# A change to a kernel

A Trainium2 kernel in raw Bass. Each change is traced through the code before it is run; then its result is given, and at the end why.

## The inputs

From the reference program:

~~~python
D_MODEL = 1024
BATCH = 1
SEQ = 512
DEPTH = 2
N_META = 16
BLOCK = 128
WINDOW = 128
ROPE_THETA = 10000.0
EPS = 1e-6
NEG = -1e30
SWA_HEADS = 8
SWA_KV_HEADS = 2
SWA_HEAD_DIM = 64
SWA_GROUP = SWA_HEADS // SWA_KV_HEADS
MLA_HEADS = 8
MLA_Q_RANK = 256
MLA_KV_RANK = 128
MLA_NOPE_DIM = 64
MLA_ROPE_DIM = 32
MLA_V_DIM = 64
MLA_QK_DIM = MLA_NOPE_DIM + MLA_ROPE_DIM
SWA_Q_W = SWA_HEADS * SWA_HEAD_DIM
SWA_KV_W = SWA_KV_HEADS * SWA_HEAD_DIM
MLA_OUT_W = MLA_HEADS * MLA_V_DIM
MIX_W = SWA_Q_W + MLA_OUT_W
IN_W = SWA_Q_W + 2 * SWA_KV_W + MLA_Q_RANK + MLA_KV_RANK + MLA_ROPE_DIM
D_FF = -(-8 * D_MODEL // (3 * 256)) * 256
kernel_name = "hymba_swa_sink_mla_hybrid"
_drawn_inputs = setup_inputs
def setup_inputs(seed: int = 0) -> dict:
    key = jax.random.key(seed)
    ks = jax.random.split(key, 20)
    f32 = jnp.float32
    nrm = lambda k, shape, scale: jax.random.normal(k, shape, f32) * scale
    gain = lambda k, shape: 1.0 + 0.02 * jax.random.normal(k, shape, f32)
    return {
        "x": nrm(ks[0], (BATCH, SEQ, D_MODEL), 1.0),
        "meta_tokens": nrm(ks[1], (N_META, D_MODEL), 1.0),
        "attn_norm": gain(ks[2], (DEPTH, D_MODEL)),
        "w_in": nrm(ks[3], (DEPTH, D_MODEL, IN_W), D_MODEL ** -0.5),
        "q_norm": gain(ks[4], (DEPTH, MLA_Q_RANK)),
        "w_q_up": nrm(ks[5], (DEPTH, MLA_Q_RANK, MLA_HEADS * MLA_QK_DIM), MLA_Q_RANK ** -0.5),
        "kv_norm": gain(ks[6], (DEPTH, MLA_KV_RANK)),
        "w_kv_up": nrm(ks[7], (DEPTH, MLA_KV_RANK, MLA_HEADS * (MLA_NOPE_DIM + MLA_V_DIM)),
                        MLA_KV_RANK ** -0.5),
        "sinks": nrm(ks[8], (DEPTH, SWA_HEADS), 1.0),
        "out_norm_swa": gain(ks[9], (DEPTH, SWA_Q_W)),
        "out_norm_mla": gain(ks[10], (DEPTH, MLA_OUT_W)),
        "w_o": nrm(ks[11], (DEPTH, MIX_W, D_MODEL), MIX_W ** -0.5),
        "ffn_norm": gain(ks[12], (DEPTH, D_MODEL)),
        "w_gate": nrm(ks[13], (DEPTH, D_MODEL, D_FF), D_MODEL ** -0.5),
        "w_up": nrm(ks[14], (DEPTH, D_MODEL, D_FF), D_MODEL ** -0.5),
        "w_down": nrm(ks[15], (DEPTH, D_FF, D_MODEL), D_FF ** -0.5),
        "final_norm": gain(ks[16], (D_MODEL,)),
    }
def setup_inputs(seed=0):
    import zlib
    import numpy as np
    out = dict(_drawn_inputs(seed))
    spreads = {}
    factors = {'q_norm': 5.653,
     'kv_norm': 2.779,
     'sinks': 3.827,
     'out_norm_swa': 3.731,
     'out_norm_mla': 3.743,
     'ffn_norm': 4.056,
     'final_norm': 2.84}
    for name, (base, spread) in spreads.items():
        noise = np.random.default_rng([zlib.crc32(name.encode()), seed]).standard_normal(out[name].shape)
        drawn = base * np.exp(spread * noise) if base else spread * noise
        out[name] = __import__('jax').numpy.asarray(drawn.astype(out[name].dtype))
    for name, factor in factors.items():
        out[name] = (out[name] * factor).astype(out[name].dtype)
    return out
~~~

## The kernel

This version passes the check below. Parts that the changes do not touch are left out, as marked.

~~~python
from contextlib import ExitStack
import numpy as np
import concourse.bass as bass
from concourse import mybir
F32 = mybir.dt.float32
F32R = mybir.dt.float32r
ALU = mybir.AluOpType
ACT = mybir.ActivationFunctionType
AX = mybir.AxisListType
P = 128
D_MODEL = 1024
DEPTH = 2
# ... lines 13 to 28 left out
KT = D_MODEL // P
FT = D_FF // P
UNIT = KT * P
CHUNK = T // 2
U_IN, U_KV, U_Q, U_O, U_GU, U_DOWN = 0, 10, 11, 13, 21, 21 + 2 * FT
# ... lines 34 to 36 left out
RAW, SPLIT = 4, 2
O_UNITS = [(0, 0), (2, 0), (0, 1), (2, 1), (4, 0), (6, 0), (4, 1), (6, 1)]
# ... lines 39 to 50 left out
A_D = A_F + 2 * FT + 1
# ... lines 52 to 55 left out
C_ID, C_ONES, C_SEL, C_MASK, C_COS, C_SIN, C_TBL = 0, 128, 256, 320, 576, 576 + T, 576 + 2 * T
# ... lines 57 to 59 left out
def build(nc, xT, consts, gains, w_in, w_kv, w_q, w_o, w_gate, w_up, w_down, out):
    ctx = ExitStack()
    with ctx:
        base = nc.sbuf_base
        at = [-(-base // 64) * 64]
        def place(name, shape, dt=F32, offset=None):
            size = 4 * int(np.prod(shape[1:]))
            if offset is None:
                offset = at[0]
                at[0] += -(-size // 32) * 32
            return nc.alloc_sbuf_tensor_at(name, shape, dt, offset=offset)
        def sem(name):
            return ctx.enter_context(nc.semaphore(name))
# ... lines 73 to 75 left out
        raw = place("raw", [P, RAW, UNIT])
        w_hi = place("w_hi", [P, SPLIT, UNIT], F32R)
        w_lo = place("w_lo", [P, SPLIT, UNIT], F32R)
# ... lines 79 to 121 left out
        rot_a = place("rot_a", [P, T])
        rot_b = place("rot_b", [P, T])
        mix_lo_a = place("mix_lo_a", [P, 4, T], F32R, offset=z + 2048)
        gate = place("gate", [P, 2, T], offset=z)
        up = place("up", [P, 2, T], offset=z + 8 * T)
        neg_max = place("neg_max", [P, S_RING])
        row_sum = place("row_sum", [P, S_RING])
        inv_sum = place("inv_sum", [P, S_RING])
        ms = place("ms", [N_META, HEADS, N_META + 1], offset=z)
        mrow = place("mrow", [N_META, 3, HEADS], offset=z + 640)
        mpT = place("mpT", [N_META, HEADS * N_META], offset=z + 768)
        assert at[0] <= nc.sbuf_usable_end, (at[0], nc.sbuf_usable_end)
        kr_t, kr_sum = rot_a, tbl_r[0:64, :]
        first_sq = q_mla
        final = place("final", [P, KT, SEQ], offset=x0)
        ident = cst[:, C_ID:C_ID + P]
        ones = cst[:, C_ONES:C_ONES + P]
        sel = cst[0:64, C_SEL:C_SEL + 64]
        cos_t = cst[:, C_COS:C_COS + T]
        sin_t = cst[:, C_SIN:C_SIN + T]
        tbl = cst[:, C_TBL:C_TBL + T]
        ps = ctx.enter_context(nc.psum_tensor("ps", [P, 8, 512], F32))
        consts_landed = sem("consts_landed")
        h_landed = [sem(f"h_landed{k}") for k in range(KT)]
        raw_landed = [sem(f"raw_landed{k}") for k in range(RAW)]
        hi_ready = sem("hi_ready")
        lo_ready = sem("lo_ready")
        o_half_used = sem("o_half_used")
        unit_used = sem("unit_used")
        acc_ready = sem("acc_ready")
        drained = sem("drained")
        masks_ready = sem("masks_ready")
# ... lines 154 to 192 left out
        def acc0(L):
            return L * ACCS
# ... lines 195 to 200 left out
        def stat_acc(L, k):
            names = {ST_ATTN: "S1", ST_KV: "Skv", ST_Q: "Sq"}
            if L == DEPTH:
                return acc0(DEPTH)
            return acc0(L) + (PROJ.index(names[k]) if k in names else A_G + k - ST_SWA if k < ST_FFN else A_F + 1)
# ... lines 206 to 208 left out
        def wait_used(eng, n, it=0):
            L, r = divmod(n, UNITS)
            if r >= U_DOWN:
                m, x = divmod(r - U_DOWN, 4)
                if x < 3:
                    eng.wait_ge(unit_used, it * 3 + (3 * (KT * L + m) + x + 1))
                else:
                    eng.wait_ge(acc_ready, it + (acc0(L) + A_D + m + 1))
# ... lines 217 to 220 left out
            elif r >= U_O:
                m0, half = O_UNITS[r - U_O]
                if not half:
# ... lines 224 to 229 left out
            eng.wait_ge(acc_ready, it * 4 + (acc0(L) + a + 1))
        def first(L):
            return 0 if L < DEPTH - 1 else N_META
        def chunks(L):
            return [(0, CHUNK), (CHUNK, CHUNK)] if L < DEPTH - 1 else [(N_META, SEQ)]
        def acc_view(slot, L, lo=0, hi=P):
            if slot == "pT":
                return ps[lo:hi, PT_BANK:PT_BANK + 2, 0:CHUNK] if L < DEPTH - 1 else ps[lo:hi, PT_BANK, 0:SEQ]
            if L < DEPTH - 1:
                return ps[lo:hi, 2 * slot:2 * slot + 2, 0:CHUNK]
            return ps[lo:hi, 2 * slot, 0:SEQ]
        def tok_view(tile, L):
            if L < DEPTH - 1:
                return tile.rearrange("p (c n) -> p c n", c=2)
            return tile[:, N_META:T]
        def f32(ap):
            return ap.bitcast(F32)
        def drain_rank(name):
            return DRAIN.index(name) + 1
        def attn_blocks():
            for g in range(2):
                for p in range(4):
                    for half in range(2):
                        head = p + 4 * half if g == 0 else 2 * p + half
                        for b in range(NB):
                            yield g, head, b, p, half
        BLOCKS = list(attn_blocks())
        GB = len(BLOCKS) // 2
        def due(i, lag):
            return [x for x in (i - lag - 1, i - lag)
                    if 0 <= x < len(BLOCKS) and i == x + lag + (x < GB)]
        def key_range(g, b):
            diag = N_META + P * b
            if g == 0 and b:
                return diag - P, 2 * P, [b - 1, b], False
            return 0, diag + P, list(range(b + 1)), True
        def s_bank(g, b):
            return b if g == 0 else (4, 0, 1, 3)[b]
# ... lines 268 to 271 left out
        def turned(U, x, w=1):
            g, _, b, _, _ = BLOCKS[U % len(BLOCKS)]
# ... lines 274 to 279 left out
        def mix_tile(part, t):
            if t < 4:
                return (mix_hi_a if part == "hi" else mix_lo_a)[:, t, :]
            return (mix_hi_b if part == "hi" else mix_lo_b)[:, t - 4, :]
        def mix_part(dve, L, t, f):
            dve.wait_ge(mixh_ready, L * KT + t + 1)
            dve.tensor_tensor(mix_tile("lo", t)[:, f:], oT[:, t, f:], f32(mix_tile("hi", t)[:, f:]), ALU.subtract)\
               .then_inc(mix_ready, 1)
        def ffn_u(dve, u_part, L, m, f):
            g = L * G_LAYER + G_FFN + m
            dve.wait_ge(drained, acc0(L) + A_O + m + 1)
# ... lines 291 to 293 left out
        def _(sp):
            def load(n, src, width=UNIT, it=0):
                slot = n % RAW
                if n >= RAW:
                    sp.wait_ge(lo_ready, it * 4 + (n - RAW + 1))
                sp.dma_start(raw[:, slot, 0:width], src).then_inc(raw_landed[slot], 16)
            for k in range(KT):
                if k == 0:
                    sp.dma_start(gn[:, :], gains).then_inc(consts_landed, 16)
                sp.dma_start(h[:, k, :], xT[k]).then_inc(h_landed[k], 16)
                if k in (1, 4):
                    n = 0 if k == 1 else 1
                    load(n, w_in[0, n])
            sp.dma_start(cst[:, :], consts).then_inc(consts_landed, 16)
            for L in range(DEPTH):
                n0 = unit0(L)
                for j in range(2 if L == 0 else 0, 10):
                    load(n0 + j, w_in[L, j])
                load(n0 + U_KV, w_kv[L])
                for j in range(2):
                    load(n0 + U_Q + j, w_q[L, j])
                for j in range(KT):
                    load(n0 + U_O + j, w_o[L, j])
                with sp.Fori(0, FT // 2) as i:
                    for c in range(4):
                        w = w_gate if c % 2 == 0 else w_up
                        load(n0 + U_GU + c, w[L, i * 2 + c // 2], it=i)
                with sp.Fori(0, KT) as i:
                    for c, (k0, kn) in enumerate(zip(DOWN_AT, DOWN_PARTS)):
                        load(n0 + U_DOWN + c, w_down[L, i, :, k0 * P:(k0 + kn) * P], kn * P, it=i)
            for m in range(KT):
                sp.wait_ge(final_ready, m + 1)
                sp.dma_start(out[m], final[:, m, :]).then_inc(stored, 16)
            sp.wait_ge(stored, 16 * KT)
        @block.gpsimd
        def _(pool):
# ... lines 330 to 339 left out
            def product(f, L, par, step=0):
                pool.wait_ge(silu_done, step + (L * FT + f + 1))
                pool.wait_ge(drained, step * 2 + (acc0(L) + A_F + 2 * f + 3))
# ... lines 343 to 346 left out
            for L in range(DEPTH):
# ... lines 348 to 361 left out
        def _(act):
            def hi(n, width=UNIT, it=0):
                act.wait_ge(raw_landed[n % RAW], it * 16 + 16 * (n // RAW + 1))
                if n >= SPLIT:
                    wait_used(act, n - SPLIT, it)
                act.activation(w_hi[:, n % SPLIT, 0:width], raw[:, n % RAW, 0:width], ACT.Copy)\
                   .then_inc(hi_ready, 1)
# ... lines 369 to 373 left out
            def gained(m, gain, f):
                act.activation(u_hi[:, m, f:], h[:, m, f:], ACT.Copy, scale=gain).then_inc(uh_ready, 1)
            def root(L, k, dst, f=0):
                act.wait_ge(var_ready, stat(L, k) + 1)
                act.activation(dst[:, f:], var[:, f:], ACT.Sqrt).then_inc(r_ready, 1)
            def latent_squares(L, j, k, jj):
                act.wait_ge(drained, acc0(L) + drain_rank(["kva", "qa0", "qa1"][j]))
                square(c_raw[:, j, :], L, k, jj)
            def latent_hi(L, j):
                act.wait_ge(latent_ready, 3 * L + j + 1)
                act.activation(c_hi[:, j, :], c_raw[:, j, :], ACT.Copy).then_inc(ch_ready, 1)
            def rotary_keys(L, j):
                act.wait_ge(drained, acc0(L) + drain_rank("KRS"))
                act.activation(k_mla[64:P, 2 * j:2 * j + 2, :], kr_sum.unsqueeze(1).broadcast_to([64, 2, T]),
                               ACT.Copy).then_inc(krope_ready, 1)
            def nope(L, j):
                a = PROJ.index(f"n{j}")
                act.wait_ge(acc_ready, acc0(L) + a + 1)
                s = a % 4
                for e in range(2):
                    ins = act.activation(k_mla[0:64, 2 * j + e, :].rearrange("p (c n) -> p c n", c=2),
                                         ps[64 * e:64 * e + 64, 2 * s:2 * s + 2, 0:CHUNK], ACT.Copy)
                ins.then_inc(n_copied, 1)
            def swap(L, name, scale, before):
                a = PROJ.index(name)
                s = a % 4
                act.wait_ge(acc_ready, acc0(L) + a + 1)
                if before:
                    act.wait_ge(drained, acc0(L) + drain_rank(before))
                for qd in range(4):
                    o = 32 * (qd ^ 1)
                    ins = act.activation(swapped[o:o + 32, :].rearrange("p (c n) -> p c n", c=2),
                                         ps[32 * qd:32 * qd + 32, 2 * s:2 * s + 2, 0:CHUNK],
                                         ACT.Copy, scale=scale)
                ins.then_inc(swap_ready, 1)
            def attention(L):
                u0, f = L * len(BLOCKS), first(L)
                def copy_pT(i):
                    g, _, b, _, _ = BLOCKS[i]
# ... lines 413 to 417 left out
                    act.activation(pT[:, U % 2, 0:w * P], turned(U, 0, w), ACT.Copy).then_inc(pT_copied, 1)
                def exponential(i):
                    g, _, b, _, _ = BLOCKS[i]
# ... lines 421 to 428 left out
                for i in range(len(BLOCKS) + 4):
                    for x in due(i, 3):
                        copy_pT(x)
                    if i < len(BLOCKS):
                        exponential(i)
                    for g in range(2 if L < DEPTH - 1 else 0):
# ... lines 435 to 444 left out
            def pair_squares(L, p):
                act.wait_ge(o_copied, L * 8 + p + 1)
                if p % 4 == 0 and L < DEPTH - 1:
                    act.wait_ge(m_dve, 20 * L + 10 * (p // 4 + 1))
                square(oT[:, p, first(L):], L, ST_SWA + p // 4, p % 4, first(L))
            def mix_part(L, t):
                f = first(L)
                act.wait_ge(mixf_ready, L * KT + t + 1)
                act.activation(mix_tile("hi", t)[:, f:], oT[:, t, f:], ACT.Copy).then_inc(mixh_ready, 1)
            def meta_exponential(L, g):
                w = N_META + (1 if g == 0 else 0)
                act.wait_ge(m_dve, 20 * L + 10 * g + 4)
                act.activation(ms[:, :, 0:w], ms[:, :, 0:w], ACT.Exp).then_inc(m_exp, 1)
            hi(0)
            for m in range(KT):
                if m == 0:
                    act.wait_ge(consts_landed, 16)
                act.wait_ge(h_landed[m], 16)
                gained(m, gn[:, G_ATTN + m:G_ATTN + m + 1], 0)
                act.activation(first_sq[:, m, :], h[:, m, :], ACT.Square).then_inc(sq_made, 1)
                if m == 3:
                    hi(1)
            for L in range(DEPTH):
                n0, f = unit0(L), first(L)
                gl = L * G_LAYER
                hi(n0 + 2)
                root(L, ST_ATTN, r_main)
                hi(n0 + 3)
                latent_squares(L, 0, ST_KV, 0)
                hi(n0 + 4)
                latent_squares(L, 1, ST_Q, 0)
                hi(n0 + 5)
                latent_squares(L, 2, ST_Q, 1)
                root(L, ST_KV, r_kv)
                hi(n0 + 6)
                swap(L, "ka", 1.0, None)
                for j in range(4):
                    hi(n0 + 7 + j)
# ... lines 483 to 489 left out
                hi(n0 + 11)
                for j in range(4):
                    nope(L, j)
                hi(n0 + 12)
                hi(n0 + 13)
                hi(n0 + 14)
                attention(L)
                hi(n0 + U_O + 2)
                root(L, ST_MLA, r_q, f)
                for t in range(4, KT):
                    mix_part(L, t)
                    if t == 5:
                        hi(n0 + U_O + 3)
                for j, (m0, half) in enumerate(O_UNITS):
                    if 2 <= j < KT - 1:
                        hi(n0 + U_O + j + 2)
                    if half:
                        for m in (m0, m0 + 1):
                            act.wait_ge(drained, acc0(L) + A_O + m + 1)
                            gained(m, gn[:, gl + G_FFN + m:gl + G_FFN + m + 1], f)
                            square(h[:, m, f:], L, ST_FFN, m, f)
                    if j == KT - 1:
                        hi(n0 + U_O + j + 2)
                def silu(p, step=0):
                    act.wait_ge(drained, step * 2 + (acc0(L) + A_F + 2 * p + 2))
                    act.activation(gate[:, p % 2, f:], gate[:, p % 2, f:], ACT.Silu).then_inc(silu_done, 1)
                def act_part(p, at_tile, step=0):
# ... lines 517 to 519 left out
                    act.activation(act_hi[:, at_tile, f:], up[:, p % 2, f:], ACT.Copy).then_inc(acth_ready, 1)
                for p in range(2):
                    hi(n0 + U_GU + 2 * p + 2)
# ... lines 523 to 525 left out
                    hi(n0 + U_GU + 2 * p + 3)
                    act_part(p, p)
                with act.Fori(0, FT // 2 - 1) as i:
                    for c in range(2):
                        hi(n0 + U_GU + 2 * c + 6, it=i)
                        silu(c + 2, step=i * 2)
                        hi(n0 + U_GU + 2 * c + 7, it=i)
                        act_part(c + 2, i * 2 + c + 2, step=i * 2)
                def down(m, step=0, at_m=None, last=False):
                    at_m = m if at_m is None else at_m
                    for c in range(4):
                        n = n0 + U_DOWN + 4 * m + 2 + c
                        if last and c >= 2:
                            if L == DEPTH - 1:
                                continue
                            hi(n)
                            continue
                        hi(n, P * DOWN_PARTS[(2 + c) % 4], it=step)
                    act.wait_ge(drained, step + (acc0(L) + A_D + m + 1))
                    if not isinstance(at_m, int):
                        act.nop(nofuse=True)
                    if L < DEPTH - 1:
                        gained(at_m, gn[:, bass.ds(at_m + (gl + G_LAYER + G_ATTN), 1)] if at_m is not m else
                               gn[:, gl + G_LAYER + G_ATTN + m:gl + G_LAYER + G_ATTN + m + 1], 0)
                    square(h[:, at_m, f:], L + 1, 0, m, f, step=step)
                with act.Fori(0, KT - 1) as i:
                    down(0, step=i, at_m=i)
                down(KT - 1, last=True)
            root(DEPTH, 0, r_main, N_META)
        @block.vector
        def _(dve):
            def lo(n, width=UNIT, it=0):
                dve.wait_ge(hi_ready, it * 4 + (n + 1))
                dve.tensor_tensor(w_lo[:, n % SPLIT, 0:width], raw[:, n % RAW, 0:width],
                                  f32(w_hi[:, n % SPLIT, 0:width]), ALU.subtract).then_inc(lo_ready, 1)
            def u_part(m, gain, f, n, step=0, at_m=None):
                at_m = m if at_m is None else at_m
                dve.wait_ge(uh_ready, step + (n + 1))
                dve.scalar_tensor_tensor(out=u_lo[:, at_m, f:], in0=h[:, at_m, f:], scalar=gain,
                                         in1=f32(u_hi[:, at_m, f:]), op0=ALU.mult, op1=ALU.subtract)\
                   .then_inc(u_ready, 1)
            def mean_square(L, k, a, slot, count, f_layer, rank=None, part=None):
                s = stat(L, k)
                v = tok_view(var[:, :], f_layer)
                if part:
                    q0 = first(f_layer) + (part - 1) * (T - first(f_layer)) // 4
                    q1 = first(f_layer) + part * (T - first(f_layer)) // 4
                    dve.wait_ge(drained, a + 1)
                    ins = dve.reciprocal(var[:, q0:q1], var[:, q0:q1])
                    if part == 4:
                        ins.then_inc(var_ready, 1)
                    return
                rank = a + 1 if rank is None else rank
                dve.wait_ge(acc_ready, a + 1)
                if s:
                    dve.wait_ge(r_ready, s)
                dve.tensor_scalar(v, acc_view(slot, f_layer), 1.0 / count, EPS, ALU.mult, ALU.add)\
                   .then_inc(drained, 1)
                if part == 0:
                    return
                dve.wait_ge(drained, rank)
                dve.reciprocal(v, v).then_inc(var_ready, 1)
            def two(ap):
                return ap.rearrange("p (c n) -> p c n", c=2)
            def proj_wait(L, name):
                a = PROJ.index(name)
                dve.wait_ge(acc_ready, acc0(L) + a + 1)
# ... lines 593 to 598 left out
            def rotate(L, name, dst, scale, j):
                s = proj_wait(L, name)
                dve.wait_ge(swap_ready, 5 * L + j + 1)
                if L or j:
                    dve.wait_ge(drained, acc0(L) + drain_rank(name) - 1)
# ... lines 604 to 607 left out
                dve.tensor_tensor(dst, rot_a[:, :], rot_b[:, :], ALU.add).then_inc(drained, 1)
# ... lines 609 to 620 left out
            def values(L, name, dst, dst_meta):
                s = proj_wait(L, name)
                dve.tensor_copy(dst, ps[:, 2 * s, :].rearrange("p (b n) -> p b n", b=NB))
                dve.tensor_copy(dst_meta, ps[0:N_META, 2 * s + 1, 0:P]).then_inc(drained, 1)
            def meta_masked(L, g):
# ... lines 626 to 637 left out
                dve.tensor_tensor(ms[:, :, 0:w], ms[:, :, 0:w],
                                  mrow[:, 0, :].unsqueeze(2).broadcast_to([N_META, HEADS, w]),
                                  ALU.subtract).then_inc(m_dve, 1)
# ... lines 641 to 659 left out
            def attention(L):
                u0, f = L * len(BLOCKS), first(L)
                def put_sink(i):
                    g, head, b, _, _ = BLOCKS[i]
# ... lines 664 to 667 left out
                def row_max(i):
                    g, head, b, _, _ = BLOCKS[i]
# ... lines 670 to 673 left out
                    if g == 0:
                        n += 1
                        dve.wait_ge(sink_put, L * GB + i + 1)
# ... lines 677 to 687 left out
                def normalise(i):
                    g, _, b, _, _ = BLOCKS[i]
# ... lines 690 to 695 left out
                    dve.wait_ge(pv_done, u0 + 8 * p + 8)
                    dve.tensor_copy(oT[:, p, N_META:], ps[:, O_BANK, :]).then_inc(o_copied, 1)
                put_sink(0)
                for i in range(len(BLOCKS) + 4):
                    for x in due(i, 5):
                        if x % 8 == 7:
                            copy_o(x // 8)
                    if i <= GB:
                        for x in due(i, 1):
                            invert(x)
                        row_max(i)
                        for x in due(i, 1):
                            normalise(x)
                        if i + 1 < GB:
                            put_sink(i + 1)
                    else:
                        if i < len(BLOCKS):
# ... lines 713 to 716 left out
                    for g in range(2 if L < DEPTH - 1 else 0):
# ... lines 718 to 720 left out
                    if i == STAT_AT:
                        mean_square(L, ST_SWA, acc0(L) + A_G, "pT", 4 * P, L, part=0)
                    if STAT_AT < i <= STAT_AT + 4:
                        mean_square(L, ST_SWA, acc0(L) + A_G, "pT", 4 * P, L, part=i - STAT_AT)
# ... lines 725 to 729 left out
            def mix_full(L, t):
                f, g = first(L), t // 4
                gain = gn[:, L * G_LAYER + G_SWA + t:][:, 0:1]
                if t % 4 == 0:
                    dve.wait_ge(r_ready, stat(L, ST_SWA + g) + 1)
                dve.scalar_tensor_tensor(out=oT[:, t, f:], in0=oT[:, t, f:], scalar=gain, in1=(r_kv, r_q)[g][:, f:],
                                         op0=ALU.mult, op1=ALU.mult).then_inc(mixf_ready, 1)
            lo(0)
            dve.wait_ge(consts_landed, 16)
            for m in range(KT):
                dve.wait_ge(h_landed[m], 16)
                u_part(m, gn[:, G_ATTN + m:G_ATTN + m + 1], 0, m)
                if m == 3:
                    lo(1)
            dve.wait_ge(consts_landed, 32)
            dve.tensor_copy(ident_r[:, :], ident).then_inc(masks_ready, 1)
            dve.tensor_copy(mask_r[:, :], cst[:, C_MASK:C_MASK + 2 * P]).then_inc(masks_ready, 1)
            for L in range(DEPTH):
                n0, a0, f = unit0(L), acc0(L), first(L)
                gl = L * G_LAYER
                mean_square(L, ST_ATTN, a0 + PROJ.index("S1"), 1, D_MODEL, 0, a0 + 1)
                lo(n0 + 2)
                dve.wait_ge(r_ready, stat(L, ST_ATTN) + 1)
                scaled(L, "kva", c_raw[:, 0, :], r_main[:, :]).then_inc(drained, 1)
# ... lines 754 to 758 left out
                dve.tensor_tensor(two(kr_t[0:64, :]), bank(s, 0, 64), two(tbl_r[64:P, :]), ALU.mult)\
                   .then_inc(drained, 1)
                lo(n0 + 3)
                scaled(L, "qa0", c_raw[:, 1, :], r_main[:, :]).then_inc(drained, 1)
                lo(n0 + 4)
                scaled(L, "qa1", c_raw[:, 2, :], r_main[:, :]).then_inc(drained, 1)
                lo(n0 + 5)
                mean_square(L, ST_KV, a0 + PROJ.index("Skv"), PROJ.index("Skv") % 4, KV_RANK, 0)
                s = proj_wait(L, "KRS")
                dve.tensor_copy(two(kr_sum), bank(s, 64, P)).then_inc(drained, 1)
                lo(n0 + 6)
                rotate(L, "ka", k_swa[:, :], 1.0, 0)
                mean_square(L, ST_Q, a0 + PROJ.index("Sq"), PROJ.index("Sq") % 4, Q_RANK, 0)
                for j in range(4):
                    lo(n0 + 7 + j)
# ... lines 774 to 782 left out
                scaled(L, "va", vT_swa[:, :], r_main[:, :]).then_inc(drained, 1)
                lo(n0 + 11)
                values(L, "VA", v_swa[:, :, :], v_swa_meta[:, :])
                for j in range(2):
                    s = proj_wait(L, f"V{j}")
                    dve.tensor_copy(v_mla[:, 2 * j:2 * j + 2, :], ps[:, 2 * s:2 * s + 2, :]).then_inc(drained, 1)
                s = proj_wait(L, "VM")
                dve.tensor_copy(v_mla_meta[:, :], ps[0:N_META, 2 * s, :]).then_inc(drained, 1)
                lo(n0 + 12)
                for j in range(HEADS):
# ... lines 793 to 795 left out
                    dve.scalar_tensor_tensor(out=two(q_mla[:, j, :]), in0=bank(s), scalar=MLA_SCALE, in1=two(tbl),
                                             op0=ALU.mult, op1=ALU.mult)\
                       .then_inc(drained, 1 if j < HEADS - 1 else 1 + len(ACT_DRAIN))
                    if j % 4 == 3:
                        lo(n0 + 13 + j // 4)
                attention(L)
                mean_square(L, ST_MLA, a0 + A_G + 1, "pT", 4 * P, L)
                lo(n0 + U_O + 2)
# ... lines 804 to 808 left out
                lo(n0 + U_O + 3)
                def add_h(a, slot, m, hn, step=0, at_m=None):
                    at_m = m if at_m is None else at_m
                    dve.wait_ge(acc_ready, step + (a + 1))
                    hv = tok_view(h[:, at_m, :], L)
                    dve.tensor_tensor(hv, hv, acc_view(slot, L), ALU.add).then_inc(drained, 1)
                for j, (m0, half) in enumerate(O_UNITS):
                    if 2 <= j < KT - 1:
                        lo(n0 + U_O + j + 2)
                    if half:
                        for m in (m0, m0 + 1):
                            add_h(a0 + A_O + m, m % 4, m, 0)
# ... lines 821 to 823 left out
                lo(n0 + U_O + KT + 1)
                def scale_acc(a, slot, dst, step=0):
                    dve.wait_ge(acc_ready, step + (a + 1))
                    dve.tensor_tensor(tok_view(dst, L), acc_view(slot, L), tok_view(r_main[:, :], L), ALU.mult)\
                       .then_inc(drained, 1)
                def act_part(p, tile, step=0):
                    dve.wait_ge(acth_ready, step + (L * FT + p + 1))
                    dve.tensor_tensor(act_lo[:, tile, f:], up[:, p % 2, f:], f32(act_hi[:, tile, f:]),
                                      ALU.subtract).then_inc(act_ready, 1)
                a1 = a0 + A_F
                mean_square(L, ST_FFN, a1 + 1, 1, D_MODEL, L, a1 + 1)
                for p in range(2):
                    lo(n0 + U_GU + 2 * p + 2)
# ... lines 837 to 842 left out
                    lo(n0 + U_GU + 2 * p + 3)
                    scale_acc(a1 + i_up, i_up % 4, up[:, p, :])
                with dve.Fori(0, FT // 2 - 1) as i:
                    for c in range(2):
                        p, j = c + 2, 5 + 2 * c
                        lo(n0 + U_GU + 2 * p + 2, it=i)
                        scale_acc(a1 + j, j % 4, gate[:, c, :], step=i * 4)
                        act_part(p - 1, i * 2 + (p - 1), step=i * 2)
                        lo(n0 + U_GU + 2 * p + 3, it=i)
                        scale_acc(a1 + j + 1, (j + 1) % 4, up[:, c, :], step=i * 4)
                act_part(FT - 1, FT - 1)
                a2 = a0 + A_D
                u0 = 2 * KT * L + 2 * KT
                def down(m, step=0, it=None, last=False):
                    for c in range(4):
                        n = n0 + U_DOWN + 4 * m + 2 + c
                        if last and c >= 2:
                            if L < DEPTH - 1:
                                lo(n)
                            continue
                        lo(n, P * DOWN_PARTS[(2 + c) % 4], it=step)
                    add_h(a2 + m, m % 2, m, 0, step=step, at_m=None if it is None else it)
                def next_u(m, step=0, at_m=None):
                    if L < DEPTH - 1:
                        gbase = gl + G_LAYER + G_ATTN
                        gain = gn[:, gbase + m:gbase + m + 1] if at_m is None else \
                            gn[:, bass.ds(at_m + gbase, 1)]
                        dve.wait_ge(drained, step + (a2 + m + 1))
                        u_part(m, gain, 0, u0 + m, step=step, at_m=at_m)
# ... lines 872 to 874 left out
                with dve.Fori(0, KT // 2 - 2) as i:
                    for c in range(2):
                        down(c + 2, step=i * 2, it=i * 2 + (c + 2))
                        next_u(c + 1, step=i * 2, at_m=i * 2 + (c + 1))
                down(KT - 2)
                next_u(KT - 3)
                down(KT - 1, last=True)
                next_u(KT - 2)
                next_u(KT - 1)
            mean_square(DEPTH, 0, acc0(DEPTH), 2, D_MODEL, DEPTH - 1)
            dve.wait_ge(r_ready, stat(DEPTH, 0) + 1)
            for m in range(KT):
                dve.scalar_tensor_tensor(out=final[:, m, :], in0=h[:, m, N_META:], scalar=gn[:, G_FINAL + m:G_FINAL + m + 1],
                                         in1=r_main[:, N_META:], op0=ALU.mult, op1=ALU.mult).then_inc(final_ready, 1)
        @block.tensor
        def _(pe):
            def split_products(outs, n, tiles, rhs, begin, end):
                for x, (j, k, m_cols) in enumerate(tiles):
                    wh = w_hi[:, n % SPLIT, j:j + m_cols]
                    wl = w_lo[:, n % SPLIT, j:j + m_cols]
# ... lines 895 to 903 left out
            def ones_product(slot, L, f):
                for o, (c, cn) in acc_outs(slot, L):
                    mm = pe.matmul(o, ones, sq_sum[:, c:c + cn], start=True, stop=True)
                return mm
            def statistics(L, k, slot, f_layer):
                pe.wait_ge(sq_added, added0(L, k) + STAT_TILES[k] + 1 if k or L < DEPTH else
                           added0(DEPTH, 0) + KT + 1)
                ones_product(slot, f_layer, 0).then_inc(acc_ready, 1)
            def project(L):
                n0, a0 = unit0(L), acc0(L)
                for a, name in enumerate(PROJ):
                    slot = a % 4
                    if a >= 4:
                        before = PROJ[:a - 3]
                        pe.wait_ge(drained, a0 + max(drain_rank(x) for x in before if x in DRAIN))
                        if "n0" in before:
                            pe.wait_ge(n_copied, len(ACT_DRAIN) * L + sum(x in ACT_DRAIN for x in before))
                    if name in UNIT_OF:
                        n = n0 + UNIT_OF[name]
                        pe.wait_ge(lo_ready, n + 1)
                        cols = 64 if name == "kr" else P
                        outs = acc_outs(slot, 0, cols)
                        for k in range(KT):
                            if name == "kva":
                                pe.wait_ge(u_ready, 2 * KT * L + k + 1)
                            mm = split_products(outs, n, [(k * P, k, cols)], (u_hi, u_lo), k == 0, k == KT - 1)
                        mm.then_inc(acc_ready, 1)
                    elif name in ("S1", "Skv", "Sq"):
                        if a == 1 and L == 0:
                            pe.wait_ge(consts_landed, 32)
                        statistics(L, {"S1": ST_ATTN, "Skv": ST_KV, "Sq": ST_Q}[name], slot, 0)
                    elif name == "KRS":
                        pe.wait_ge(drained, a0 + drain_rank("kr"))
# ... lines 937 to 940 left out
                    elif name == "VA":
                        pe.wait_ge(drained, a0 + drain_rank("va"))
# ... lines 943 to 947 left out
                    elif name[0] == "V":
                        wide = slice(HEADS * NOPE, HEADS * (NOPE + V_DIM))
# ... lines 950 to 952 left out
                        for c, t0, tn in blocks:
                            for y, (lat, w) in enumerate(((c_hi, w_hi), (c_hi, w_lo), (c_lo, w_hi))):
# ... lines 955 to 957 left out
                    elif name[0] == "n":
                        j = int(name[1])
                        n = n0 + U_KV
                        if j == 0:
                            pe.wait_ge(lo_ready, n + 1)
# ... lines 963 to 965 left out
                    else:
                        j = int(name[1])
                        n = n0 + U_Q + j // 4
                        if j % 4 == 0:
                            pe.wait_ge(lo_ready, n + 1)
# ... lines 971 to 984 left out
            def v_rows(g, head, b):
                c = 64 * (head // 4) if g == 0 else 64 * head
                if b is None:
# ... lines 988 to 1006 left out
            def meta_outputs(L, g):
                pe.wait_ge(m_dve, 20 * L + 10 * g + 8)
                for head in range(HEADS):
                    p, half = (head % 4, head // 4) if g == 0 else (head // 2, head % 2)
                    c = 384 + N_META * p
                    mm = pe.matmul(ps[64 * half:64 * half + 64, META_BANK, c:c + N_META],
# ... lines 1013 to 1015 left out
            def attention(L):
                u0 = L * len(BLOCKS)
                def scores(i):
                    g, head, b, _, _ = BLOCKS[i]
                    U = u0 + i
                    k0, n, _, _ = key_range(g, b)
                    if i >= S_RING:
                        pe.wait_ge(exp_ready, U - S_RING + 1)
                        if i == GB + NB - 1:
                            pe.wait_ge(exp_ready, u0 + GB)
                        if g and b == 0 and i > GB + S_RING:
                            pe.wait_ge(pT_copied, U - S_RING)
                    q = q_rows(g, head, N_META + P * b, P)
                    if i == GB and L < DEPTH - 1:
# ... lines 1030 to 1034 left out
                    else:
                        pe.matmul(ps[:, s_bank(g, b), 0:n], q, k_rows(g, head, k0, n), start=True, stop=False)
# ... lines 1037 to 1040 left out
                def turn(i):
                    g, _, b, _, _ = BLOCKS[i]
# ... lines 1043 to 1046 left out
                    if g and b == NB - 1 and i < len(BLOCKS) - 1:
# ... lines 1048 to 1051 left out
                def outputs(i):
                    g, head, b, p, half = BLOCKS[i]
# ... lines 1054 to 1058 left out
                    o = ps[64 * half:64 * half + 64, O_BANK, P * b:P * b + P]
# ... lines 1060 to 1063 left out
                        mm = pe.matmul(o, v_rows(g, head, kb), pT[:, U % 2, c0 + P * x:c0 + P * x + P],
                                       start=x == 0 and not meta, stop=x == len(blocks) - 1)
                    mm.then_inc(pv_done, 1)
                scores(0)
                scores(1)
                for i in range(len(BLOCKS) + 4):
                    for x in (i + 1, i + 2):
                        if x < len(BLOCKS) and x == i + 2:
                            scores(x)
                    for x in due(i, 2):
                        turn(x)
                    for x in due(i, 4):
                        outputs(x)
                    for g in range(2 if L < DEPTH - 1 else 0):
                        for step, work in ((0, meta_scores), (4, meta_turn), (7, meta_outputs)):
                            if i == META_AT[g] + step:
                                work(L, g)
                    if i == STAT_AT:
                        pe.wait_ge(pT_copied, u0 + STAT_AT - 1)
                        statistics(L, ST_SWA, "pT", L)
                        pe.wait_ge(drained, acc0(L) + A_G + 1)
            for L in range(DEPTH):
                n0, a0 = unit0(L), acc0(L)
                project(L)
                pe.wait_ge(drained, a0 + A_G)
# ... lines 1089 to 1091 left out
                def unit(n, slot, tiles, rhs, begin, end, step=0):
                    pe.wait_ge(lo_ready, step + (n + 1))
                    split_products(acc_outs(slot, L), n, tiles, rhs, begin, end)\
                        .then_inc(acc_ready if end else unit_used, 1)
                whole = [(k * P, k, P) for k in range(KT)]
                mix = (lambda t: mix_tile("hi", t), lambda t: mix_tile("lo", t))
                pe.wait_ge(mix_ready, L * KT + 4)
                for j, (m0, half) in enumerate(O_UNITS):
                    n = n0 + U_O + j
                    pe.wait_ge(lo_ready, n + 1)
                    for k in range(4):
                        if half:
                            pe.wait_ge(mix_ready, L * KT + 4 + k + 1)
                        for m in (m0, m0 + 1):
                            if not half and k == 0 and m >= 4:
                                pe.wait_ge(drained, a0 + A_O + m - 3)
                            if not half and k == 0 and m == 3:
                                pe.wait_ge(o_copied, 8 * L + 8)
                            mm = split_products(acc_outs(m % 4, L), n,
                                                [((4 * (m - m0) + k) * P, 4 * half + k, P)], mix,
                                                half == 0 and k == 0, half == 1 and k == 3)
                            if half and k == 3:
                                mm.then_inc(acc_ready, 1)
                    if not half:
                        mm.then_inc(o_half_used, 1)
                    if j == 0:
                        statistics(L, ST_MLA, "pT", L)
                        pe.wait_ge(drained, a0 + A_G + 2)
                a1 = a0 + A_F
                for j, i_acc in enumerate((0, 2, 3, 4)):
                    if i_acc < 4:
                        pe.wait_ge(drained, a0 + A_O + 4 + i_acc + 1)
                    if j == 0:
                        pe.wait_ge(lo_ready, n0 + U_GU + 1)
# ... lines 1126 to 1130 left out
                        pe.wait_ge(drained, a0 + A_O + 4 + 2)
                        statistics(L, ST_FFN, 1, L)
                        continue
                    if i_acc == 4:
                        pe.wait_ge(drained, a1 + 2)
                    unit(n0 + U_GU + j, i_acc % 4, whole, (u_hi, u_lo), True, True)
                with pe.Fori(0, FT // 2 - 1) as i:
                    for c in range(4):
                        pe.wait_ge(drained, i * 4 + (a1 + 5 + c - 3))
                        unit(n0 + U_GU + 4 + c, (5 + c) % 4, whole, (u_hi, u_lo), True, True, step=i * 4)
                a2 = a0 + A_D
                pe.wait_ge(drained, a2)
                with pe.Fori(0, KT // 2) as i:
                    for c in range(2):
                        pe.wait_ge(drained, i * 2 + (a2 + c - 1))
                        for x, (k0, kn) in enumerate(zip(DOWN_AT, DOWN_PARTS)):
                            pe.wait_ge(act_ready, L * FT + k0 + kn)
                            unit(n0 + U_DOWN + 4 * c + x, c, [(k * P, k0 + k, P) for k in range(kn)],
                                 (act_hi, act_lo), x == 0, x == 3, step=i * 8)
            statistics(DEPTH, 0, 2, DEPTH - 1)
def _tables():
    pos = np.arange(T, dtype=np.float32)
    def angles(d):
        inv = np.float32(10000.0) ** (-np.arange(0, d, 2, dtype=np.float32) / np.float32(d))
        return inv.astype(np.float32)[:, None] * pos[None, :]
    a, b = angles(SWA_DIM), angles(ROPE)
    cos_a = np.concatenate([np.cos(a)] * 4)
    sin_a = np.concatenate([-np.sin(a), np.sin(a)] * 2)
    tbl = np.concatenate([np.ones((NOPE, T)), np.cos(b), np.cos(b), -np.sin(b), np.sin(b)])
    ident = np.eye(P)
    ones = np.ones((P, P))
# ... lines 1162 to 1166 left out
    return np.concatenate([ident, ones, sel, prev, cur, cos_a, sin_a, tbl], axis=1).astype(np.float32)
def _orders():
# ... lines 1169 to 1174 left out
    w_in = np.concatenate([kva, kr, kr[swap], np.zeros(64, int), qa, k, q_tiles, v])
# ... lines 1176 to 1179 left out
    return w_in, w_kv, w_q, q_tiles
# ... lines 1181 to 1183 left out
def _o_units(w):
    units = [w[:, m:m + 2, :, 4 * half:4 * half + 4].transpose(0, 2, 1, 3, 4).reshape(DEPTH, P, UNIT)
             for m, half in O_UNITS]
# ... lines 1187 to 1189 left out
def kernel(x, meta_tokens, attn_norm, w_in, q_norm, w_q_up, kv_norm, w_kv_up, sinks,
# ... lines 1191 to 1198 left out
    for l in range(DEPTH):
# ... lines 1200 to 1204 left out
    arrays = {
# ... lines 1206 to 1208 left out
        "w_in_t": _tiles(np.asarray(w_in)[:, :, o_in], KT).reshape(DEPTH, 10, P, UNIT),
        "w_kv_t": np.asarray(w_kv_up)[:, :, o_kv],
        "w_q_t": _tiles(np.asarray(w_q_up)[:, :, o_q], 2).reshape(DEPTH, 2, 4, P, 2 * P)
            .transpose(0, 1, 3, 2, 4).reshape(DEPTH, 2, P, UNIT),
# ... lines 1213 to 1225 left out
~~~

## The check

Each version is built for the chip and then run in the instruction-level simulator with its race detector on. The run must end, and the outputs must be finite and agree with the reference within bounds. A version can fail by a data race, a semaphore race, a deadlock, NaN or inf, wrong values, a read of memory that it has not written, or a refusal by the build. The simulator fills memory that was never written with NaN and refuses most reads of bytes that still belong to an earlier tile. The race detector takes semaphore waits and drains, with what follows from them, as order. Queue order serves between TensorE's matmuls and transposes, except in the row-tile case below; on another engine it does not order a compute instruction's write after an earlier compute instruction's read, whatever the distance. It also counts as data races, when nothing orders them, two engines on one PSUM bank and 32-partition quadrant, reads included; two matmuls from different row tiles of one tiling mode into one bank and quadrant; and two Pool instructions in which different Q7 cores both read or both write the same 16 partitions, the cores being counted from each operand's start partition. A wait on an engine's compute instruction covers its earlier compute instructions. Most reads of SBUF or PSUM bytes last written under another tensor's name are refused, padding included.

## Change 1, to the kernel above

~~~diff
--- before.py
+++ after.py
@@ -257,7 +257,7 @@
         GB = len(BLOCKS) // 2
         def due(i, lag):
             return [x for x in (i - lag - 1, i - lag)
-                    if 0 <= x < len(BLOCKS) and i == x + lag + (x < GB)]
+                    if 0 <= x < len(BLOCKS) and i == x + lag + 1]
         def key_range(g, b):
             diag = N_META + P * b
             if g == 0 and b:
@@ -700,7 +700,7 @@
                     for x in due(i, 5):
                         if x % 8 == 7:
                             copy_o(x // 8)
-                    if i <= GB:
+                    if i < len(BLOCKS):
                         for x in due(i, 1):
                             invert(x)
                         row_max(i)
~~~

### Trace

1. The diff, hunk by hunk.
   - `due(i, lag)`: the iteration for block x becomes `x + lag + 1` for every x. Before, blocks with x >= GB ran at `x + lag`. In the printed lines it schedules `turn`, `outputs`, `copy_pT`, `invert`, `normalise` and `copy_o`, so it touches the PT and O banks, `pT_copied` and `pv_done`.
   - Vector `attention`: the branch holding `invert`, `row_max`, `normalise` and `put_sink` now covers `i < len(BLOCKS)` instead of `i <= GB`.

2. Sizes. `attn_blocks` yields 2 * 4 * 2 * NB blocks. `s_bank` has four entries for b, and SEQ 512 over 128 gives NB = 4. So len(BLOCKS) = 64 and GB = 32. All three engines' loops are `range(len(BLOCKS) + 4)`, so i runs 0..67.

3. First trips. For x = 0, `turn` has lag 2 and runs at i = 3, and `outputs` has lag 4 and runs at i = 5. Both match the old schedule for x < GB. Group 0 therefore keeps its timing, and differences begin at x = 32: `turn(32)` moves from i = 34 to 35 and `outputs(32)` from 36 to 37. In the old form two x fell due at one i around GB; the new form gives exactly one x per i.

4. Vector branch. Does the wider branch run anything illegal? At i = 33..63 it calls `invert(i - 2)`, `row_max(i)` and `normalise(i - 2)`. `put_sink(i + 1)` is guarded by `i + 1 < GB`, so no sink is written for group 1. `row_max` waits on `sink_put` only for g == 0. At i = 64, `due(64, 1)` gives x = 62, and at 65 it gives 63. Those fall to the else branch, whose body is left out. The order there is now `invert` before `row_max`, and both are Vector instructions of different blocks. Nothing printed fails at this point.

5. Last trips of `outputs` on TensorE. `due(i, 4)` needs i = x + 5. At i = 67 it gives x = 62, while x = 63 needs i = 68, which the loop never reaches. The old rule gave i = 63 + 4 = 67, inside the loop. So `outputs(63)` is never emitted and its `mm.then_inc(pv_done, 1)` is missing. Layer 0 emits outputs 0..62, so `pv_done` stops at 63.

6. Who needs the 64th increment? `copy_o(7)` does `dve.wait_ge(pv_done, u0 + 8 * p + 8)`, which is 64 for L = 0. Inside the loop it would need i = 63 + 6 = 69. The old rule gave 68, also past 67, so the passing code must call it in the lines left out after the loop. Either way `o_copied` cannot reach 8: if called, it waits for 64 with 63 available; if not called, the increment is absent. TensorE still has `pe.wait_ge(o_copied, 8 * L + 8)` at m == 3 of the O units ahead of it. It cannot pass that to reach layer 1, whose outputs would be the only other source of `pv_done`. This is a hang.

7. Is there an earlier block? At i == STAT_AT, TensorE does `pe.wait_ge(pT_copied, u0 + STAT_AT - 1)`. `copy_pT` increments once per block, so this needs the copy of block STAT_AT - 2. By then TensorE has issued turns only up to x = STAT_AT - 3, since `turn` now runs at x + 3. That yields at most STAT_AT - 2 copies. The next turn lies behind this wait in TensorE's own stream. Under the old rule for x >= GB, `turn(STAT_AT - 2)` was issued in this same iteration, just above. STAT_AT's value is not printed. It must lie past GB, because the SWA statistic sums all group 0 outputs and their copies. The wait can then never be met: a cycle in layer 0.

8. `scores(x)` for g = 1, b == 0 and x > GB + S_RING waits for `pT_copied` at `U - S_RING`. At iteration x - 2, turns through x - 6 have been issued, so count x - 5 is possible. If S_RING is 4 the wait needs x - 4, and TensorE sticks there first, at x = 40 in iteration 38. S_RING is not printed, so this is only a possible third stop of the same kind.

9. Could a race precede it? The visible group 1 waits are counts of specific blocks (`exp_ready`, `pT_copied`, `pv_done`). Moving turns and outputs later keeps their block order. The waits inside `turn` and `outputs` are left out, and no printed line loses an ordering before the stop.

10. Weighing. Step 7 stops TensorE on every schedule, and step 5 independently removes an increment that later waits require. Both are certain and of the same class. The forecast is a deadlock in the attention of layer 0.

Verdict before the run: it deadlocks (chance of passing: 2 in 100).

### Result

The version deadlocked.

~~~text
DeadlockException: Deadlock detected!
simulate(): machine quiescent with 12 timeline(s) still parked — deadlock:
  Core 0: PE waits for ACT, ACT waits for PE.
  The program has branches, so an instruction said to be still to come may never run.
  Core 0: PE is stuck at I-5520 (Matmult, kernel.py:1036): pT_copied (Sem141) is 35 and must be >= 36. ACT I-991 (Activation, kernel.py:418) would add 1, but comes 1 instruction after I-990, where ACT is stuck; 92 more instructions would add to it.
  Core 0: ACT is stuck at I-990 (EventSemaphore, just before kernel.py:418): pT_done (Sem140) is 35 and must be >= 36. PE I-5529 (Matmult, kernel.py:1050) would add 1, but comes 7 instructions after I-5520, where PE is stuck; 92 more instructions would add to it.
  Core 0: PL is stuck at I-428 (Memset, kernel.py:334): acc_ready (Sem117) is 30 and must be >= 31. PE I-5592 (Matmult, kernel.py:906) would add 1, but comes 55 instructions after I-5520, where PE is stuck; 72 more instructions would add to it.
  Core 0: SP is stuck at I-149 (DMACopy, kernel.py:299): lo_ready (Sem114) is 15 and must be >= 16. DVE I-3001 (TensorTensor, kernel.py:559) would add 1, but comes 145 instructions after I-2765, where DVE is stuck; 90 more instructions would add to it.
  Core 0: DVE is stuck at I-2765 (EventSemaphore, just before kernel.py:679): s_ready (Sem134) is 40 and must be >
~~~

## Trying a fix

Step 8 found it: with S_RING 4, line 1036 is `scores(40)`, wanting `pT_copied` 36 against 35, while `turn(35)` comes later. Steps 5 and 7 hold too. Turns and outputs must precede scores, the `STAT_AT` count falls by one, and TensorE needs another iteration.

~~~diff
--- before.py
+++ after.py
@@ -1067,12 +1067,12 @@
                 scores(0)
                 scores(1)
-                for i in range(len(BLOCKS) + 4):
-                    for x in (i + 1, i + 2):
-                        if x < len(BLOCKS) and x == i + 2:
-                            scores(x)
+                for i in range(len(BLOCKS) + 5):
                     for x in due(i, 2):
                         turn(x)
                     for x in due(i, 4):
                         outputs(x)
+                    for x in (i + 1, i + 2):
+                        if x < len(BLOCKS) and x == i + 2:
+                            scores(x)
                     for g in range(2 if L < DEPTH - 1 else 0):
                         for step, work in ((0, meta_scores), (4, meta_turn), (7, meta_outputs)):
@@ -1080,5 +1080,5 @@
                                 work(L, g)
                     if i == STAT_AT:
-                        pe.wait_ge(pT_copied, u0 + STAT_AT - 1)
+                        pe.wait_ge(pT_copied, u0 + STAT_AT - 2)
                         statistics(L, ST_SWA, "pT", L)
                         pe.wait_ge(drained, acc0(L) + A_G + 1)
~~~

`turn(35)` and `outputs(33)` now precede `scores(40)`, restoring group 1's old order against scores. At `STAT_AT`, turns through `STAT_AT - 3` give exactly the count now awaited, so all issued turns are copied. Iteration 68 emits `outputs(63)`. The `copy_o` call for pair 7 likely stands after the Vector loop. The main risk is the meta work, with banks and waits left out. Passing is more likely than not. Chance of passing: 80 in 100.

The patched version passed the check.

The run confirms that the patched version passes; it was not run on a chip. The patch cures the fault and keeps both lines of the change. "Turns and outputs must precede scores" is shown for turns only: for outputs it rests on a guess at the waits left out of `copy_pT`. No run tested the new order of the outputs, the `STAT_AT` count or the longer loop alone. In group 0, turns and outputs lose their place behind that iteration's scores.

## Why change 1 failed

The deciding rule comes from the code and the message: a wait must not stand in an engine's stream before the work that alone can lead to its increment. Before the change, group 1's turns ran one iteration earlier, so the turn that this wait needs was already issued. The Trainium skill's page on debugging hangs names unsatisfiable semaphore waits as a cause of hangs, so a chip would hang too.

The trace in hindsight. The forecast of a deadlock was right. Step 8 decided it. It was left conditional because `S_RING` is unprinted; the message settles it.

Step 10 is false in "Step 7 stops TensorE on every schedule": TensorE stopped first at step 8's wait and did not reach that statistic. Step 7's counts are right: the wait asks for `STAT_AT - 1` copies, and only `STAT_AT - 2` turns are issued before it. The run stopped before that wait, so it did not test it.

Steps 5 and 6 recount correctly: `outputs(63)` falls past the loop's end. That fault was not run alone either. The patched version has neither it nor step 7's: its TensorE loop is one iteration longer, and its wait at `STAT_AT` asks for one copy less.

To carry over. When a software-pipelined loop's lag changes, count at each cross-engine wait how many producer steps the waiting engine has already issued, placing each wait before or after the work of the same iteration. Also check that the last block's iteration still lies inside the loop range.
